# A change to a kernel

A Trainium2 kernel in raw Bass. Each change is traced through the code before it is run; then its result is given, and at the end why.

## The inputs

From the reference program:

~~~python
D_MODEL = 1024
BATCH = 1
SEQ = 256
DEPTH = 1
DEC_BATCH = 8
DEC_SEQ = 16
PAST_LEN = 512
CHUNK = 64
D_CONV_A = D_MODEL
D_CONV_B = D_MODEL
K_A = 3
K_B = 31
N_GROUPS = 4
EXPERTS_PER_GROUP = 8
N_EXPERTS = N_GROUPS * EXPERTS_PER_GROUP
TOP_K_IN_GROUP = 2
D_EXPERT = D_MODEL // 2
RMS_EPS = 1e-6
LN_EPS = 1e-5
SPLITS = (D_CONV_A, 2 * D_CONV_A, 3 * D_CONV_A, 3 * D_CONV_A + D_CONV_B, 3 * D_CONV_A + 2 * D_CONV_B)
IN_COLS = 3 * D_CONV_A + 2 * D_CONV_B + 2 * D_MODEL
kernel_name = "hybrid_shortconv_conformer_hmoe_stream_step"
_drawn_inputs = setup_inputs
def setup_inputs(seed: int = 0) -> dict:
    key = jax.random.key(seed)
    ks = jax.random.split(key, 32)
    f32 = jnp.float32
    nrm = lambda k, shape, s: jax.random.normal(k, shape, f32) * s
    L = DEPTH
    return {
        "x_prompt": nrm(ks[0], (BATCH, SEQ, D_MODEL), 1.0),
        "x_sample": nrm(ks[1], (DEC_BATCH, DEC_SEQ, D_MODEL), 1.0),
        "cache_conv_a": nrm(ks[2], (L, DEC_BATCH, K_A - 1, D_CONV_A), 1.0),
        "cache_conv_b": nrm(ks[3], (L, DEC_BATCH, K_B - 1, D_CONV_B), 1.0),
        "norm1_g": 1.0 + nrm(ks[4], (L, D_MODEL), 0.02),
        "w_in": nrm(ks[5], (L, D_MODEL, IN_COLS), D_MODEL ** -0.5),
        "gate_b": nrm(ks[6], (L, 2 * D_MODEL), 0.02),
        "conv_a_w": nrm(ks[7], (L, K_A, D_CONV_A), K_A ** -0.5),
        "w_out_a": nrm(ks[8], (L, D_CONV_A, D_MODEL), D_CONV_A ** -0.5),
        "conv_b_w": nrm(ks[9], (L, K_B, D_CONV_B), K_B ** -0.5),
        "conv_b_b": nrm(ks[10], (L, D_CONV_B), 0.02),
        "ln_b_g": 1.0 + nrm(ks[11], (L, D_CONV_B), 0.02),
        "ln_b_b": nrm(ks[12], (L, D_CONV_B), 0.02),
        "w_out_b": nrm(ks[13], (L, D_CONV_B, D_MODEL), D_CONV_B ** -0.5),
        "b_out_b": nrm(ks[14], (L, D_MODEL), 0.02),
        "w_o": nrm(ks[15], (L, D_MODEL, D_MODEL), D_MODEL ** -0.5),
        "norm2_g": 1.0 + nrm(ks[16], (L, D_MODEL), 0.02),
        "router_group_w": nrm(ks[17], (L, D_MODEL, N_GROUPS), D_MODEL ** -0.5),
        "router_group_b": nrm(ks[18], (L, N_GROUPS), 0.01),
        "router_expert_w": nrm(ks[19], (L, D_MODEL, N_EXPERTS), D_MODEL ** -0.5),
        "router_expert_b": nrm(ks[20], (L, N_EXPERTS), 0.01),
        "exp_w_gate": nrm(ks[21], (L, N_EXPERTS, D_MODEL, D_EXPERT), D_MODEL ** -0.5),
        "exp_w_up": nrm(ks[22], (L, N_EXPERTS, D_MODEL, D_EXPERT), D_MODEL ** -0.5),
        "exp_w_down": nrm(ks[23], (L, N_EXPERTS, D_EXPERT, D_MODEL), D_EXPERT ** -0.5),
        "final_norm_g": 1.0 + nrm(ks[24], (D_MODEL,), 0.02),
    }
def setup_inputs(seed=0):
    import zlib
    import numpy as np
    out = dict(_drawn_inputs(seed))
    spreads = {}
    factors = {'gate_b': 4.36,
     'ln_b_g': 10.735,
     'ln_b_b': 4.188,
     'b_out_b': 3.543,
     'router_group_b': 14.795,
     'router_expert_b': 11.376,
     'final_norm_g': 8.146,
     'norm2_g': 2.94}
    for name, (base, spread) in spreads.items():
        noise = np.random.default_rng([zlib.crc32(name.encode()), seed]).standard_normal(out[name].shape)
        drawn = base * np.exp(spread * noise) if base else spread * noise
        out[name] = __import__('jax').numpy.asarray(drawn.astype(out[name].dtype))
    for name, factor in factors.items():
        out[name] = (out[name] * factor).astype(out[name].dtype)
    return out
~~~

## The kernel

This version passes the check below. Parts that the changes do not touch are left out, as marked.

~~~python
from contextlib import ExitStack
import concourse.bass as bass
from concourse import mybir
F32 = mybir.dt.float32
F32R = mybir.dt.float32r
I32 = mybir.dt.int32
U32 = mybir.dt.uint32
BF16 = mybir.dt.bfloat16
ALU = mybir.AluOpType
ACT = mybir.ActivationFunctionType
AX = mybir.AxisListType
P = 128
def trunk_program(nc, x_prompt, x_sample, cache_a, cache_b, norm1_g, w_in, gate_b, conv_a_w, w_out_a, conv_b_w,
# ... lines 14 to 16 left out
    D = x_prompt.shape[2]
    NP = x_prompt.shape[1]
    NS, TS = x_sample.shape[0], x_sample.shape[1]
    N = NP + NS * TS
    NT = N // P
    KB = D // P
    KA_TAPS, KB_TAPS = conv_a_w.shape[1], conv_b_w.shape[1]
    HA, HB = KA_TAPS - 1, KB_TAPS - 1
    NE, DE = w_gate.shape[1], w_gate.shape[3]
    NG = group_w.shape[2]
    EPG = NE // NG
    HK = DE // P
    T = 64
    HALF = 512
    RING = 6
    MAX_ITEMS = NE + 2 * N // T
    R = NG + NE
    BIG = 1.0e30
    PA = HA + NP
    SA = HA + TS
    PB, SB = HB + NP, HB + TS
    WA, WB = PA + NS * SA, PB + NS * SB
# ... lines 39 to 42 left out
    NCH = len(CHUNKS)
    GROUPS = []
# ... lines 45 to 55 left out
    AUX = [("vec", 0, "dve")]
    AUX += [("xT", k, "dve") for k in range(KB)]
    AUX += [("ca", 0, "dve")]
    AUX += [("cb", j, "act") for j in range(4)]
# ... lines 60 to 67 stand in the diff
    head = [("b", m, tap) for tap in range(1, HEAD) for m in range(KB // 2, KB)]
    for q, n in ((4, 8), (5, 8), (7, 8)):
        PRODUCTS[q] += [head.pop(0) for _ in range(n)]
# ... lines 71 to 76 left out
    MEAN_AT, VAR_AT, NEW_AT = 13, 14, 9
    def aux(name, j=0):
# ... lines 79 to 86 stand in the diff
        def sem(name):
            return ctx.enter_context(nc.semaphore(name))
        bank = [ctx.enter_context(nc.psum_tensor(f"bank{i}", [P, 512], F32)) for i in range(8)]
        arena_at = -(-nc.sbuf_base // 32) * 32
        arena = sb("arena", [P, RING * 4096])
        same_at = -(-nc.sbuf_base // 32) * 32
        same = sb("same", [P, 4 * KB * N])
# ... lines 94 to 96 left out
        ACTS = 4 * KB * N
# ... lines 98 to 105 left out
        x2T = at("x2T", [P, KB, N], F32, same_at)
# ... lines 107 to 110 left out
        n_tok = at("n_tok", [P, NT, D], F32, same_at + 3 * ACTS)
        merged = at("merged", [P, KB, N], F32, same_at + 3 * ACTS)
        merged_lo = at("merged_lo", [P, KB, N], F32R, same_at + 3 * ACTS)
        x_tok = sb("x_tok", [P, NT, D])
        tails = n_tok[:, :, :].rearrange("p t d -> p (t d)")[:, 0:KB * NS * (HA + HB)].rearrange(
            "p (k n) -> p k n", k=KB)
        ua = sb("ua", [P, KB * WA])
        ub = sb("ub", [P, KB * WB])
        tmp = sb("tmp", [P, HALF // P, N])
        stage = sb("stage", [P, 2, D])
        product = stage[:, :, :].rearrange("p a d -> p (a d)")[:, 0:NPS * N].rearrange("p (s n) -> p s n", s=NPS)
        vec = sb("vec", [P, KB, NV])
# ... lines 123 to 128 stand in the diff
        rbias = sb("rbias", [P, R])[:, :]
        down_rank = sb("down_rank", [P, NE])[:, :]
        table = sb("table", [1, 3 * NE + 2], I32)
        pairs_before = sb("pairs_before", [1, NE + 2])[:, :]
# ... lines 133 to 143 left out
        g2 = ub[:, 0:D]
        gf = ub[:, D:2 * D]
        junk = ub[:, 2 * D:3 * D]
        rw = ub[:, 3 * D:3 * D + KB * R].rearrange("p (k r) -> p k r", k=KB)
# ... lines 148 to 155 left out
        y_sb = stage[:, 0, :]
        diagonal = x2T[:, 0:4, :]
        spread_rows = x2T[:, 4:8, :]
        spread_back = cva[:, 4, :]
# ... lines 160 to 162 left out
        def scratch(n, rows=P):
            a = rt[0:rows, cols[0]:cols[0] + n]
            cols[0] += n
            return a
        x_in = sem("x_in")
# ... lines 168 to 173 stand in the diff
        lo_ready = sem("lo_ready")
        half_done = sem("half_done")
# ... lines 176 to 186 left out
        consts = sem("consts")
        hist_zero = sem("hist_zero")
        ssq_ready = sem("ssq_ready")
        root_in = sem("root_in")
        root_out = sem("root_out")
        normed = sem("normed")
# ... lines 193 to 195 left out
        aux_done = sem("aux_done")
        act_aux = sem("act_aux")
        dve_aux = sem("dve_aux")
# ... lines 199 to 205 left out
        stage_out = [sem(f"stage_out{i}") for i in range(2)]
        tails_ready = sem("tails_ready")
        masks_ready = sem("masks_ready")
        exp_in = sem("exp_in")
        exp_out = sem("exp_out")
        counts_ready = sem("counts_ready")
        tables_ready = sem("tables_ready")
# ... lines 213 to 215 left out
        gathered = sem("gathered")
# ... lines 217 to 225 left out
        y_ready = sem("y_ready")
        slots_ready = sem("slots_ready")
        coefs_ready = sem("coefs_ready")
        diagonal_ready = sem("diagonal_ready")
        own_slot_ready = sem("own_slot_ready")
        back_part = sem("back_part")
        back_ready = sem("back_ready")
# ... lines 233 to 235 left out
        def wait_group_read(eng, g):
            by_act = GROUPS[g][0] in BY_ACT
            n = sum((x[0] in BY_ACT) == by_act for x in GROUPS[:g + 1])
            eng.wait_ge(act_grp if by_act else dve_grp, n)
        def wait_aux_read(eng, a):
            n = sum(x[2] == AUX[a][2] for x in AUX[:a + 1])
            eng.wait_ge(act_aux if AUX[a][2] == "act" else dve_aux, n)
# ... lines 243 to 260 left out
        lg = scratch(NT * R).rearrange("p (i r) -> p i r", i=NT)
        gmax = scratch(NT)
# ... lines 263 to 282 stand in the diff
        nbs = new_b_sample.rearrange("l s h d -> (l s h) d")
        OUT_DST = [new_a_prompt.rearrange("l b h d -> (l b h) d"), new_a_sample.rearrange("l s h d -> (l s h) d"),
# ... lines 285 to 287 left out
        ACT_AUX_NEW = sum(x[2] == "act" for x in AUX[:aux("mean")])
        WO_LAST = [[i for i, x in enumerate(GROUPS) if x == ("Wo", t, NCH - 1)][0] for t in range(NT)]
        XE = bank[0][:, 0:KB * T]
        G, U = bank[1][0:T, :], bank[1][T:2 * T, :]
        HT = bank[2][:, 0:HK * T]
        Y = bank[3]
        def back(t):
            return bank[4 + 2 * (t % 2)], bank[5 + 2 * (t % 2)]
        block = ctx.enter_context(nc.Block())
        @block.sync
# ... lines 298 to 304 stand in the diff
                    sp.wait_ge(lo_ready, u - NW + 1)
                w, c0 = (w_sq[s], half * HALF) if s in w_sq else (w_in_k, SECTION[s] * D + half * HALF)
                sp.dma_start(raw[u % NW][:, :, :], w[:, k0:k0 + UK, c0:c0 + HALF]).then_inc(unit_in[u % NW], 16)
            def expert_weights(e, par, first):
                for c in range(3):
                    slot = 3 * par + c
                    if first:
                        sp.wait_ge(lo_ready, UNITS)
# ... lines 313 to 316 left out
                    dst, src = (deep(slot), w_dn) if c == 2 else (wide(slot), w_gu[c])
# ... lines 318 to 328 left out
        def _(pool):
# ... lines 330 to 332 left out
            pool.iota(own_slot, pattern=[[0, 2]], base=0, channel_multiplier=1,
                      allow_small_or_imprecise_dtypes=True).then_inc(consts, 1)
            pool.affine_select(out=ident[:], in_=ident[:], pattern=[[1, P]], compare_op=ALU.not_equal, fill=1.0,
                               base=0, channel_multiplier=-1).then_inc(consts, 1)
            pool.affine_select(out=before[:], in_=ones[:], pattern=[[1, P]], compare_op=ALU.is_gt, fill=0.0,
                               base=0, channel_multiplier=-1).then_inc(consts, 1)
            pool.iota(iota[:], pattern=[[1, T]], base=0, channel_multiplier=0,
                      allow_small_or_imprecise_dtypes=True).then_inc(consts, 1)
            pool.iota(down_rank, pattern=[[-1, NE]], base=NE, channel_multiplier=0,
# ... lines 342 to 347 stand in the diff
                pool.wait_ge(hi_ready, u + 1)
                if u >= NW:
                    wait_unit_used(pool, u - NW)
                pool.tensor_tensor(w_lo[u % NW][:, :, :], raw[u % NW][:, :, :], w_hi[u % NW][:, :, :].bitcast(F32),
                                   ALU.subtract).then_inc(lo_ready, 1)
            low_part(0)
            low_part(1)
            for q, (s, half) in enumerate(CHUNKS):
# ... lines 356 to 374 left out
                for m in range(4 * half, 4 * half + 4):
# ... lines 376 to 379 left out
                    elif s == "gA":
                        wait_group_read(pool, group("gA", m))
                        pool.tensor_tensor(merged[:, m, :], merged[:, m, :], tmp[:, m % 4, :], ALU.mult)\
                            .then_inc(gate_a_merged, 1)
                    elif s == "Wb":
                        pool.wait_ge(merged_hi_ready, m + 1)
                        pool.tensor_tensor(merged_lo[:, m, :], merged[:, m, :], x_hi[:, m, :].bitcast(F32),
                                           ALU.subtract).then_inc(merged_lo_ready, 1)
            for i in range(NT):
# ... lines 389 to 394 stand in the diff
                    .then_inc(part_ready[2], 1)
        @block.scalar
# ... lines 397 to 403 stand in the diff
            for i in range(NT):
                act.activation(cva[:, :, :].rearrange("p k n -> p (k n)")[:, i * D:(i + 1) * D], x_tok[:, i, :],
                               ACT.Square, accum_out=small[:, i:i + 1]).then_inc(ssq_ready, 1)
            act.wait_ge(root_in, 1)
            act.activation(small[:, 8:8 + NT], small[:, 4:4 + NT], ACT.Sqrt).then_inc(root_out, 1)
            def read_aux(a):
                name, j, eng = AUX[a]
                if eng != "act":
                    return
                b = bank[4 + a % 4]
                act.wait_ge(aux_done, a + 1)
                if name == "cb":
                    t, mh = j // 2, j % 2
                    for m in range(4):
                        dst = ub_k[:, 4 * mh + m, PB:WB].rearrange("p (s n) -> p s n", s=NS)[
                            :, 4 * t:4 * t + 4, 0:HB]
                        src = b[:, m * 4 * HB:(m + 1) * 4 * HB].rearrange("p (s n) -> p s n", s=4)
                        last = act.activation(dst, src, ACT.Copy)
                    last.then_inc(act_aux, 1)
                elif name == "new":
                    t, half = j // 2, j % 2
                    n = OUT_ROWS[t]
                    if t < 2 and half == 0:
                        wait_aux_read(act, aux("ca"))
                    if t >= 2 and half == 0:
                        act.wait_ge(stage_out[t % 2], 16 * (t // 2))
                    act.activation(stage[0:n, t % 2, half * 512:(half + 1) * 512], b[0:n, :], ACT.Copy)\
                       .then_inc(act_aux, 1)
                    if half == 1:
# ... lines 433 to 439 stand in the diff
                act.wait_ge(unit_in[u % NW], 16 * (u // NW + 1))
                if u >= NW:
                    wait_unit_used(act, u - NW)
                act.activation(w_hi[u % NW][:, :, :], raw[u % NW][:, :, :], ACT.Copy).then_inc(hi_ready, 1)
            high_part(0)
            act.wait_ge(dve_aux, 1)
# ... lines 446 to 553 left out
            act.dma_start(g2, norm2_g.to_broadcast([P, D])).then_inc(g_in, 16)
            act.dma_start(gf, final_g.rearrange("(a d) -> a d", a=1).to_broadcast([P, D])).then_inc(g_in, 16)
            act.dma_start(rw[:, :, 0:NG], group_w.rearrange("l (k p) g -> p (l k) g", p=P)).then_inc(rw_in, 16)
            act.dma_start(rw[:, :, NG:R], expert_w.rearrange("l (k p) g -> p (l k) g", p=P)).then_inc(rw_in, 16)
            act.dma_start(rbias[:, 0:NG], group_b.to_broadcast([P, NG])).then_inc(rw_in, 16)
            act.dma_start(rbias[:, NG:R], expert_b.to_broadcast([P, NE])).then_inc(rw_in, 16)
            for i in range(NT):
                wait_group_read(act, WO_LAST[i])
# ... lines 562 to 575 stand in the diff
                act.wait_ge(rest_ready, i + 1)
                act.activation(parts[1][:, i, :], n_tok[:, i, :], ACT.Copy).then_inc(part_ready[1], 1)
            def put_on_diagonals(j, column):
                for i in range(NT):
                    act.activation(diagonal[:, j, i * P:(i + 1) * P], ident[:, :], ACT.Copy, scale=column[:, i:i + 1])\
                       .then_inc(diagonal_ready, 1)
            act.wait_ge(coefs_ready, 1)
            for c in range(2):
# ... lines 584 to 590 stand in the diff
            items = act.value_load(table[0:1, 2 * NE:2 * NE + 1], min_val=NE, max_val=MAX_ITEMS)
            xe_f = xe.rearrange("p k t -> p (k t)")
            act.wait_ge(gathered, 1)
            act.activation(xe_f, XE, ACT.Copy).then_inc(xe_ready, 1)
            with act.Fori(0, items) as i:
# ... lines 596 to 598 left out
                act.activation(hidT.rearrange("p k t -> p (k t)"), HT, ACT.Copy).then_inc(hidT_ready, 1)
                act.wait_ge(gathered, i + 2)
                act.activation(xe_f, XE, ACT.Copy).then_inc(xe_ready, 1)
            last_back = act.value_load(table[0:1, 3 * NE + 1:3 * NE + 2], min_val=NE // 2, max_val=MAX_ITEMS)
            for i in range(NT):
                act.wait_ge(tile_added, last_back * NT + (NT + i + 1))
# ... lines 605 to 611 stand in the diff
                dst = y_prompt[0, i * P:(i + 1) * P, :] if i < NP // P else y_sample.rearrange("s t d -> (s t) d")
                act.dma_start(dst, n_tok[:, i, :]).then_inc(y_out, 16)
            act.wait_ge(y_out, 16 * NT)
            act.wait_ge(stage_out[0], 48)
            act.wait_ge(stage_out[1], 32)
        @block.vector
        def _(dve):
            chain = [0]
            def link(ins):
                chain[0] += 1
                ins.then_inc(dve_chain, 1)
                dve.wait_ge(dve_chain, chain[0])
            def rms_scale(n_ssq, n_root, src, mid, root, inv):
                dve.wait_ge(ssq_ready, n_ssq)
                dve.tensor_scalar(mid, src, 1.0 / D, 1e-6, ALU.mult, ALU.add).then_inc(root_in, 1)
                dve.wait_ge(root_out, n_root)
                link(dve.reciprocal(inv, root))
# ... lines 629 to 632 left out
            def read_aux(a):
                name, j, eng = AUX[a]
                if eng != "dve":
                    return
                b = bank[4 + a % 4]
                dve.wait_ge(aux_done, a + 1)
                if name == "vec":
                    dve.tensor_copy(vec[:, :, :].rearrange("p k v -> p (k v)"), b[:, 0:KB * NV]).then_inc(dve_aux, 1)
                elif name == "xT":
                    dve.wait_ge(dve_aux, 1)
                    dve.wait_ge(x_hi_ready, j + 1)
                    dve.scalar_tensor_tensor(x_lo[:, j, :], b[:, 0:N], vec[:, j, V_N1:V_N1 + 1],
                                             x_hi[:, j, :].bitcast(F32), ALU.mult, ALU.subtract).then_inc(dve_aux, 1)
                elif name == "ca":
                    for m in range(KB):
                        dst = ua_k[:, m, PA:WA].rearrange("p (s n) -> p s n", s=NS)[:, :, 0:HA]
                        src = b[:, m * NS * HA:(m + 1) * NS * HA].rearrange("p (s n) -> p s n", s=NS)
# ... lines 650 to 656 stand in the diff
            ops = [0]
            def conv_b(half, tap):
                for m in range(4 * half, 4 * half + 4):
                    w = vec[:, m, V_CB + tap:V_CB + tap + 1]
                    if half == 1 and tap == HEAD:
                        dve.wait_ge(product_added, product_number("b", m, HEAD - 1))
                    for part, (src, dst) in enumerate(zip(ub_new(m, tap), both(cvb[:, m, :]))):
                        if tap == 0:
                            ins = dve.tensor_scalar(dst, src, w, vec[:, m, V_CBB:V_CBB + 1], ALU.mult, ALU.add)
                        else:
                            if (m, part) in conv_b_at:
                                dve.wait_ge(conv_b_ops, conv_b_at[m, part])
                            ins = dve.scalar_tensor_tensor(dst, src, w, dst, ALU.mult, ALU.add)
# ... lines 670 to 701 left out
            for q, (s, half) in enumerate(CHUNKS):
# ... lines 703 to 729 left out
                if q == VAR_AT:
                    a = aux("var")
                    dve.wait_ge(aux_done, a + 1)
                    dve.tensor_scalar(sq[:, 1, :], bank[4 + a % 4][:, 0:N], 1.0 / D, 1e-5, ALU.mult, ALU.add)\
                       .then_inc(dve_aux, 1)
                    wait_aux_read(dve, a)
                    dve.tensor_copy(small[:, 41:42], small[:, 12:13]).then_inc(root_in, 1)
                    dve.wait_ge(root_out, 2)
# ... lines 738 to 756 stand in the diff
                link(dve.tensor_reduce(best, values, AX.X, ALU.max))
                link(dve.tensor_tensor(ta, values, spread(best, n), ALU.is_equal))
# ... lines 759 to 813 stand in the diff
                       .then_inc(pick_half, 1)
                for i in range(NT):
                    dve.wait_ge(pick_half, pick_base + i + 1)
                    last = dve.scalar_tensor_tensor(pick[:, i, :], iota[:, :], slot_rem[:, 1, i:i + 1],
                                                    pick[:, i, :], ALU.is_equal, ALU.add)
                last.then_inc(picked, 1)
# ... lines 820 to 825 stand in the diff
                    dve.wait_ge(tile_added, c * NT + t + 1)
                    for h in range(2):
# ... lines 828 to 847 stand in the diff
                if c is not None:
                    add_rows(c)
                mine = slice(T, 2 * T) if c is None else slice(0, 2 * T)
# ... lines 851 to 866 left out
            with dve.Fori(0, NE // 2) as pair:
                for side in range(2):
                    n = dve.value_load(table[0:1, bass.ds(pair * 2 + side, 1)], min_val=1, max_val=N // T)
                    first = dve.value_load(table[0:1, bass.ds(pair * 2 + (side + NE), 1)], min_val=0,
                                           max_val=MAX_ITEMS - 1)
                    back_first = dve.value_load(table[0:1, bass.ds(pair * 2 + (side + 2 * NE + 1), 1)], min_val=0,
                                                max_val=MAX_ITEMS - 1)
# ... lines 874 to 880 left out
            last_back = dve.value_load(table[0:1, 3 * NE + 1:3 * NE + 2], min_val=NE // 2, max_val=MAX_ITEMS)
            add_rows(last_back)
            for i in range(NT):
# ... lines 884 to 890 stand in the diff
        @block.tensor
        def _(pe):
            def start_aux(a):
                if a >= 4:
                    wait_aux_read(pe, a - 4)
# ... lines 896 to 903 stand in the diff
            end_aux(last)
            for k in range(KB):
                b = start_aux(aux("xT", k))
                for i in range(NT):
                    pe.wait_ge(normed, i + 1)
                    last = pe.transpose(b[:, i * P:(i + 1) * P], n_tok[:, i, k * P:(k + 1) * P], ident[:, :])
# ... lines 910 to 942 left out
            for q, (s, half) in enumerate(CHUNKS):
# ... lines 944 to 979 left out
                if q == MEAN_AT:
                    pe.wait_ge(conv_b_ops, CONV_B_OPS)
                    b = start_aux(aux("mean"))
                    for k in range(KB):
                        last = pe.matmul(b[:, 0:N], ones[:, :], cvb[:, k, :], start=(k == 0), stop=(k == KB - 1))
                    end_aux(last)
                if q == VAR_AT:
                    pe.wait_ge(squared, KB)
                    b = start_aux(aux("var"))
# ... lines 989 to 1025 stand in the diff
                        for i in range(NT):
                            last = pe.matmul(XE[:, k * T:(k + 1) * T], parts[c][:, i, k * P:(k + 1) * P],
# ... lines 1028 to 1042 stand in the diff
                    last = pe.matmul(b[:, :], spread_back[:, t * P:(t + 1) * P], y_sb[:, h * HALF:(h + 1) * HALF],
                                     start=True, stop=True)
                last.then_inc(combined, 1)
            def item(i, slots, filled, c):
# ... lines 1047 to 1072 left out
                for k in range(HK):
                    for h in range(2):
                        last = pe.matmul(Y[h * T:(h + 1) * T, :], hidT[:, k, :],
                                         deep(slots[2])[:, k, h * HALF:(h + 1) * HALF],
# ... lines 1077 to 1082 stand in the diff
                    n = pe.value_load(table[0:1, bass.ds(e, 1)], min_val=1, max_val=N // T)
                    first = pe.value_load(table[0:1, bass.ds(e + NE, 1)], min_val=0, max_val=MAX_ITEMS - 1)
                    slots = [3 * par + c for c in range(3)]
                    filled = [pair * 16 + 16] * 3
                    back_first = pe.value_load(table[0:1, bass.ds(e + (2 * NE + 1), 1)], min_val=0,
                                               max_val=MAX_ITEMS - 1)
                    if par == 0:
                        with pe.Fori(0, n) as j:
                            item(first + j, slots, filled, back_first + j)
                    else:
# ... lines 1093 to 1102 stand in the diff
        "conv_b_w", "conv_b_b", "ln_b_g", "ln_b_b", "w_out_b", "b_out_b", "w_o", "norm2_g", "router_group_w",
        "router_group_b", "router_expert_w", "router_expert_b", "exp_w_gate", "exp_w_up", "exp_w_down",
# ... lines 1105 to 1122 left out
~~~

## The check

Each version is built for the chip and then run in the instruction-level simulator with its race detector on. The run must end, and the outputs must be finite and agree with the reference within bounds. A version can fail by a data race, a semaphore race, a deadlock, NaN or inf, wrong values, a read of memory that it has not written, or a refusal by the build. The simulator fills memory that was never written with NaN and refuses most reads of bytes that still belong to an earlier tile. The race detector takes semaphore waits and drains, with what follows from them, as order. Queue order serves between TensorE's matmuls and transposes, except in the row-tile case below; on another engine it does not order a compute instruction's write after an earlier compute instruction's read, whatever the distance. It also counts as data races, when nothing orders them, two engines on one PSUM bank and 32-partition quadrant, reads included; two matmuls from different row tiles of one tiling mode into one bank and quadrant; and two Pool instructions in which different Q7 cores both read or both write the same 16 partitions, the cores being counted from each operand's start partition. A wait on an engine's compute instruction covers its earlier compute instructions. Most reads of SBUF or PSUM bytes last written under another tensor's name are refused, padding included.

## Change 1, to the kernel above

~~~diff
--- before.py
+++ after.py
@@ -60,8 +60,9 @@
     OUT_TILES = ["ap", "as", "bp", "bs0", "bs1"]
     AUX += [("new", j, "act") for j in range(2 * len(OUT_TILES))]
     AUX += [("mean", 0, "dve"), ("var", 0, "dve")]
-    AUX += [("x2T", k, "act" if k % 2 else "dve") for k in range(KB)]
-    AUX += [("logit", 0, "dve"), ("pos", 0, "dve"), ("table", 0, "dve")]
+    AUX += [("x2T", j, "act" if j % 2 else "dve") for j in range(2 * NT)]
+    AUX += [("logit", i, "dve") for i in range(NT)]
+    AUX += [("pos", 0, "dve"), ("table", 0, "dve")]
     AUX += [("spread", j, "act") for j in range(4)]
     HEAD = 7
     PRODUCTS = {q: [] for q in range(NCH)}
@@ -79,8 +80,8 @@
         return AUX.index([a for a in AUX if a[0] == name and a[1] == j][0])
     V_N1, V_GATE, V_CA, V_CB = 0, 1, 3, 3 + KA_TAPS
     V_CBB = V_CB + KB_TAPS
-    V_LNG, V_LNB, V_BO = V_CBB + 1, V_CBB + 2, V_CBB + 3
-    NV = V_BO + 1
+    V_LNG, V_LNB, V_BO, V_N2 = V_CBB + 1, V_CBB + 2, V_CBB + 3, V_CBB + 4
+    NV = V_N2 + 1
     with ExitStack() as ctx:
         def sb(name, shape, dt=F32):
             return ctx.enter_context(nc.sbuf_tensor(name, shape, dt))
@@ -123,6 +124,10 @@
         ident = sb("ident", [P, P])
         ones = sb("ones", [P, P])
         before = sb("before", [P, P])
+        ones_b = sb("ones_b", [P, P], BF16)
+        before_b = sb("before_b", [P, P], BF16)
+        table_sums = sb("table_sums", [NE, 2 * NE + 1], BF16)
+        steps = sb("steps", [NE, N // T - 1])
         iota = sb("iota", [P, T])
         small = sb("small", [P, 48])
         own_slot = small[:, 46:48]
@@ -168,6 +173,7 @@
         vec_in = sem("vec_in")
         cache_in = sem("cache_in")
         rw_in = sem("rw_in")
+        rw_scaled = sem("rw_scaled")
         g_in = sem("g_in")
         unit_in = [sem(f"unit_in{i}") for i in range(NW)]
         hi_ready = sem("hi_ready")
@@ -263,20 +269,22 @@
         ghot = scratch(NT * NG).rearrange("p (i g) -> p i g", i=NT)
         gexp = scratch(NT * NG).rearrange("p (i g) -> p i g", i=NT)
         le = scratch(NT * NE).rearrange("p (i e) -> p i e", i=NT)
-        hot = [scratch(NT * NE).rearrange("p (i e) -> p i e", i=NT) for _ in range(2)]
+        hots = scratch(2 * NT * NE).rearrange("p (c i e) -> p c i e", c=2, i=NT)
+        hot = [hots[:, c] for c in range(2)]
+        hot_slots = scratch(2 * NT * NE).rearrange("p (c i e) -> p c i e", c=2, i=NT)
+        both_b = scratch(NT * NE // 2).bitcast(BF16).rearrange("p (i e) -> p i e", i=NT)
+        ntile_b = scratch(P // 2, NE).bitcast(BF16)
         t0 = scratch(NT * NE).rearrange("p (i e) -> p i e", i=NT)
         t1 = scratch(NT * NE).rearrange("p (i e) -> p i e", i=NT)
-        both_hot = scratch(NT * NE).rearrange("p (i e) -> p i e", i=NT)
         top = [scratch(NT) for _ in range(2)]
         dexp = scratch(NT)
         coef = [scratch(NT) for _ in range(2)]
         psum_g = scratch(NT)
-        slot_f = [scratch(NT) for _ in range(2)]
+        slot_f = scratch(2 * NT).rearrange("p (c i) -> p c i", c=2)
         slot_rem = scratch(2 * NT).rearrange("p (c i) -> p c i", c=2)
         cnt = scratch(1, NE)
-        ntile = scratch(1, NE)
-        ntile_b = scratch(P, NE)
-        prefix = scratch(2 * NE + 1, NE)
+        more = scratch(1, NE)
+        more_each = scratch(N // T - 1, NE)
         base_slot = scratch(NE)
         assert cols[0] <= 4 * N
         OUT_ROWS = [HA, NS * HA, HB, NS // 2 * HB, NS // 2 * HB]
@@ -298,7 +306,7 @@
         def _(sp):
             sp.dma_start(x_tok[:, 0:NP // P, :], x_prompt[0].rearrange("(i p) d -> p i d", p=P)).then_inc(x_in, 16)
             sp.dma_start(x_tok[:, NP // P, :], x_sample.rearrange("s t d -> (s t) d")).then_inc(x_in, 16)
-            sp.wait_ge(vec_in, 16 * 8)
+            sp.wait_ge(vec_in, 16 * 9)
             for u in range(UNITS):
                 (s, half), k0 = CHUNKS[u // 2], u % 2 * UK
                 if u >= NW:
@@ -342,6 +350,13 @@
                       allow_small_or_imprecise_dtypes=True).then_inc(consts, 1)
             pool.iota(pairs_before.rearrange("a (p s) -> a p s", s=2), pattern=[[1, NE // 2 + 1], [1, 2]], base=0,
                       channel_multiplier=0, allow_small_or_imprecise_dtypes=True).then_inc(consts, 1)
+            pool.iota(steps[:], pattern=[[T, N // T - 1]], base=T, channel_multiplier=0,
+                      allow_small_or_imprecise_dtypes=True).then_inc(consts, 1)
+            pool.wait_ge(consts, 9)
+            for dst, src in ((ones_b[:], ones[:]), (before_b[:], before[:]), (table_sums[:, 0:NE], ident[0:NE, 0:NE]),
+                             (table_sums[:, NE:2 * NE], before[0:NE, 0:NE]),
+                             (table_sums[:, 2 * NE:], ones[0:NE, 0:1])):
+                pool.tensor_copy(dst, src).then_inc(consts, 1)
             pool.memset(ua_k[:, :, 0:HA], 0.0).then_inc(hist_zero, 1)
             pool.memset(ub_k[:, :, 0:HB], 0.0).then_inc(hist_zero, 1)
             def low_part(u):
@@ -389,6 +404,9 @@
                 pool.wait_ge(part_ready[0], i + 1)
                 pool.tensor_tensor(n_tok[:, i, :], n_tok[:, i, :], parts[0][:, i, :], ALU.subtract)\
                     .then_inc(rest_ready, 1)
+            pool.wait_ge(stage_out[0], 48)
+            pool.memset(y_sb, 0.0).then_inc(y_ready, 1)
+            pool.memset(spread_back, 0.0).then_inc(back_ready, 1)
             for i in range(NT):
                 pool.wait_ge(part_ready[1], i + 1)
                 pool.tensor_tensor(parts[2][:, i, :], n_tok[:, i, :], parts[1][:, i, :], ALU.subtract)\
@@ -397,7 +415,7 @@
         def _(act):
             rows = [(V_N1, norm1_g), (V_GATE, gate_b.rearrange("l (a d) -> (l a) d", d=D)),
                     (V_CA, conv_a_w.rearrange("l k d -> (l k) d")), (V_CB, conv_b_w.rearrange("l k d -> (l k) d")),
-                    (V_CBB, conv_b_b), (V_LNG, ln_b_g), (V_LNB, ln_b_b), (V_BO, b_out_b)]
+                    (V_CBB, conv_b_b), (V_LNG, ln_b_g), (V_LNB, ln_b_b), (V_BO, b_out_b), (V_N2, norm2_g)]
             for r, src in rows:
                 act.dma_start(stage[r:r + src.shape[0], 0, :], src).then_inc(vec_in, 16)
             act.wait_ge(x_in, 32)
@@ -433,7 +451,9 @@
                         wait_aux_read(act, a)
                         act.dma_start(OUT_DST[t], stage[0:n, t % 2, :]).then_inc(stage_out[t % 2], 16)
                 elif name == "x2T":
-                    act.activation(x2T[:, j, :], b[:, 0:N], ACT.Copy).then_inc(act_aux, 1)
+                    t, h = j // 2, j % 2
+                    act.activation(x2T[:, 4 * h:4 * h + 4, t * P:(t + 1) * P],
+                                   b[:, :].rearrange("p (k n) -> p k n", k=4), ACT.Copy).then_inc(act_aux, 1)
                 elif name == "spread":
                     act.activation(spread_rows[:, j, :], b[:, 0:N], ACT.Copy).then_inc(act_aux, 1)
             def high_part(u):
@@ -562,14 +582,13 @@
                 if i:
                     act.wait_ge(ssq_ready, NT + i)
                 act.activation(junk, x_tok[:, i, :], ACT.Square, accum_out=small[:, i:i + 1]).then_inc(ssq_ready, 1)
-            act.wait_ge(root_in, 3)
-            act.activation(small[:, 8:8 + NT], small[:, 4:4 + NT], ACT.Sqrt).then_inc(root_out, 1)
-            for a in range(aux("x2T", 0), aux("logit")):
-                read_aux(a)
-            for i in range(NT):
-                act.wait_ge(aux_done, aux("x2T", KB - 1) + 1)
+                act.wait_ge(root_in, 3 + i)
+                act.activation(small[:, 8 + i:9 + i], small[:, 4 + i:5 + i], ACT.Sqrt).then_inc(root_out, 1)
+                read_aux(aux("x2T", 2 * i + 1))
+            for i in range(NT):
+                act.wait_ge(normed, NT + i + 1)
                 act.activation(parts[0][:, i, :], n_tok[:, i, :], ACT.Copy).then_inc(part_ready[0], 1)
-            act.wait_ge(exp_in, 1)
+            act.wait_ge(exp_in, 2)
             act.activation(gexp, gexp, ACT.Exp).then_inc(exp_out, 1)
             act.activation(dexp, dexp, ACT.Exp).then_inc(exp_out, 1)
             for i in range(NT):
@@ -584,7 +603,7 @@
                 put_on_diagonals(c, coef[c])
             act.wait_ge(slots_ready, 1)
             for c in range(2):
-                put_on_diagonals(2 + c, slot_f[c])
+                put_on_diagonals(2 + c, slot_f[:, c, :])
             for j in range(4):
                 read_aux(aux("spread", j))
             act.wait_ge(tables_ready, 2)
@@ -605,7 +624,7 @@
                 if i:
                     act.wait_ge(ssq_ready, 2 * NT + i)
                 act.activation(junk, x_tok[:, i, :], ACT.Square, accum_out=small[:, 16 + i:17 + i]).then_inc(ssq_ready, 1)
-                act.wait_ge(root_in, 4 + i)
+                act.wait_ge(root_in, 3 + NT + i)
                 act.activation(small[:, 24 + i:25 + i], small[:, 20 + i:21 + i], ACT.Sqrt).then_inc(root_out, 1)
             for i in range(NT):
                 act.wait_ge(normed, 2 * NT + i + 1)
@@ -650,7 +669,9 @@
                         last = dve.tensor_copy(dst, src)
                     last.then_inc(dve_aux, 1)
                 elif name == "x2T":
-                    dve.tensor_copy(x2T[:, j, :], b[:, 0:N]).then_inc(dve_aux, 1)
+                    t, h = j // 2, j % 2
+                    dve.tensor_copy(x2T[:, 4 * h:4 * h + 4, t * P:(t + 1) * P],
+                                    b[:, :].rearrange("p (k n) -> p k n", k=4)).then_inc(dve_aux, 1)
             for a in range(aux("ca")):
                 read_aux(a)
             conv_b_at = {}
@@ -738,19 +759,27 @@
                     link(dve.reciprocal(sq[:, 2, :], sq[:, 0, :]))
                     for k in range(KB):
                         dve.tensor_tensor(cvb[:, k, :], cvb[:, k, :], sq[:, 2, :], ALU.mult).then_inc(scaled, 1)
-            rms_scale(2 * NT, 3, small[:, 0:NT], small[:, 4:4 + NT], small[:, 8:8 + NT], small[:, 12:12 + NT])
+            dve.wait_ge(rw_in, 64)
+            link(dve.tensor_tensor(rw, rw, vec[:, :, V_N2:V_N2 + 1].to_broadcast([P, KB, R]), ALU.mult))
+            dve.tensor_copy(small[:, 37:38], small[:, 12:13]).then_inc(rw_scaled, 1)
+            for i in range(NT):
+                wait_group_read(dve, WO_LAST[i])
+                dve.wait_ge(ssq_ready, NT + i + 1)
+                dve.tensor_scalar(small[:, 4 + i:5 + i], small[:, i:i + 1], 1.0 / D, 1e-6, ALU.mult, ALU.add)\
+                   .then_inc(root_in, 1)
+                dve.wait_ge(root_out, 3 + i)
+                link(dve.reciprocal(small[:, 32 + i:33 + i], small[:, 8 + i:9 + i]))
+                read_aux(aux("x2T", 2 * i))
             dve.wait_ge(g_in, 32)
             for i in range(NT):
-                dve.scalar_tensor_tensor(n_tok[:, i, :], x_tok[:, i, :], small[:, 12 + i:13 + i], g2,
+                dve.scalar_tensor_tensor(n_tok[:, i, :], x_tok[:, i, :], small[:, 32 + i:33 + i], g2,
                                          ALU.mult, ALU.mult).then_inc(normed, 1)
-            for a in range(aux("x2T", 0), aux("logit")):
-                read_aux(a)
-            dve.wait_ge(rw_in, 64)
-            a = aux("logit")
-            dve.wait_ge(aux_done, a + 1)
-            link(dve.tensor_tensor(lg, bank[4 + a % 4][:, 0:NT * R].rearrange("p (i r) -> p i r", i=NT),
-                                   rbias.unsqueeze(1).to_broadcast([P, NT, R]), ALU.add))
-            dve.tensor_copy(small[:, 42:43], small[:, 12:13]).then_inc(dve_aux, 1)
+            for i in range(NT):
+                a = aux("logit", i)
+                dve.wait_ge(aux_done, a + 1)
+                dve.scalar_tensor_tensor(lg[:, i, :], bank[4 + a % 4][:, 0:R], small[:, 32 + i:33 + i], rbias,
+                                         ALU.mult, ALU.add).then_inc(dve_aux, 1)
+            wait_aux_read(dve, aux("logit", NT - 1))
             def spread(col, n):
                 return col.unsqueeze(2).to_broadcast([P, NT, n])
             def first_max(values, n, best, hot_out, ta):
@@ -759,55 +788,37 @@
                 link(dve.tensor_tensor(ta, ta, down_rank[:, 0:n].unsqueeze(1).to_broadcast([P, NT, n]), ALU.mult))
                 link(dve.tensor_reduce(psum_g, ta, AX.X, ALU.max))
                 link(dve.tensor_tensor(hot_out, ta, spread(psum_g, n), ALU.is_equal))
-            dve.wait_ge(consts, 8)
+            dve.wait_ge(consts, 14)
             first_max(lg[:, :, 0:NG], NG, gmax, ghot, t0[:, :, 0:NG])
-            link(dve.tensor_tensor(gexp, lg[:, :, 0:NG], spread(gmax, NG), ALU.subtract))
             gpen = t1[:, :, 0:NG]
             link(dve.tensor_scalar(gpen, ghot, BIG, -BIG, ALU.mult, ALU.add))
-            for i in range(NT):
-                gh = ghot[:, i, :].unsqueeze(2).to_broadcast([P, NG, EPG])
-                gp = gpen[:, i, :].unsqueeze(2).to_broadcast([P, NG, EPG])
-                lei = le[:, i, :].rearrange("p (g e) -> p g e", g=NG)
-                link(dve.tensor_tensor(lei, lg[:, i, NG:R].rearrange("p (g e) -> p g e", g=NG), gh, ALU.mult))
-                link(dve.tensor_tensor(lei, lei, gp, ALU.add))
+            link(dve.tensor_tensor(le.rearrange("p i (g e) -> p i g e", g=NG),
+                                   lg[:, :, NG:R].rearrange("p i (g e) -> p i g e", g=NG),
+                                   gpen.unsqueeze(3).to_broadcast([P, NT, NG, EPG]), ALU.add))
             first_max(le, NE, top[0], hot[0], t0)
-            link(dve.tensor_scalar(t1, hot[0], -BIG, None, ALU.mult))
-            link(dve.tensor_tensor(le, le, t1, ALU.add))
+            link(dve.scalar_tensor_tensor(le, hot[0], -BIG, le, ALU.mult, ALU.add))
             first_max(le, NE, top[1], hot[1], t0)
+            dve.tensor_tensor(both_b, hot[0], hot[1], ALU.add).then_inc(masks_ready, 1)
+            dve.tensor_tensor(gexp, lg[:, :, 0:NG], spread(gmax, NG), ALU.subtract).then_inc(exp_in, 1)
             dve.tensor_tensor(dexp, top[1], top[0], ALU.subtract).then_inc(exp_in, 1)
-            dve.tensor_tensor(both_hot, hot[0], hot[1], ALU.add).then_inc(masks_ready, 1)
-            dve.wait_ge(exp_out, 2)
-            link(dve.tensor_reduce(psum_g, gexp, AX.X, ALU.add))
-            link(dve.tensor_scalar(coef[1], dexp, 1.0, None, ALU.add))
-            link(dve.tensor_tensor(coef[1], coef[1], psum_g, ALU.mult))
-            link(dve.reciprocal(coef[0], coef[1]))
-            link(dve.tensor_tensor(coef[1], dexp, coef[0], ALU.mult))
-            dve.tensor_copy(small[:, 45:46], small[:, 12:13]).then_inc(coefs_ready, 1)
             a = aux("pos")
             b = bank[4 + a % 4]
             dve.wait_ge(aux_done, a + 1)
             link(dve.tensor_copy(cnt, b[0:NE, NT * NE:NT * NE + 1]))
-            link(dve.tensor_scalar(ntile, cnt, float(T), 1.0, ALU.is_gt, ALU.add))
-            for j in range(2, N // T):
-                link(dve.scalar_tensor_tensor(ntile, cnt, float(j * T), ntile, ALU.is_gt, ALU.add))
-            dve.tensor_scalar(ntile_b, ones[0:NE, :], ntile[:, 0:1], None, ALU.mult).then_inc(counts_ready, 1)
-            link(dve.tensor_copy(t0, b[:, 0:NT * NE].rearrange("p (i e) -> p i e", i=NT)))
-            dve.tensor_copy(small[:, 43:44], small[:, 12:13]).then_inc(dve_aux, 1)
+            link(dve.tensor_scalar(more_each, steps[:], cnt, None, ALU.is_lt))
+            link(dve.tensor_reduce(more, more_each, AX.X, ALU.add))
+            dve.tensor_scalar(ntile_b, ones[0:NE, :], more, 1.0, ALU.mult, ALU.add).then_inc(counts_ready, 1)
+            dve.tensor_copy(t0, b[:, 0:NT * NE].rearrange("p (i e) -> p i e", i=NT)).then_inc(dve_aux, 1)
             a = aux("table")
             b = bank[4 + a % 4]
             dve.wait_ge(aux_done, a + 1)
-            link(dve.tensor_scalar(base_slot, b[:, 2 * NE + 1:3 * NE + 1], float(T), None, ALU.mult))
-            dve.tensor_copy(table[:, 0:2 * NE + 1], b[0:1, 0:2 * NE + 1]).then_inc(tables_ready, 1)
-            dve.tensor_tensor(table[:, 2 * NE + 1:], b[0:1, NE:2 * NE + 1], pairs_before[:, 0:NE + 1],
-                              ALU.subtract)\
-               .then_inc(tables_ready, 1)
-            link(dve.tensor_tensor(t0, t0, base_slot.unsqueeze(1).to_broadcast([P, NT, NE]), ALU.add))
-            for c in range(2):
-                link(dve.tensor_tensor(t1, t0, hot[c], ALU.mult))
-                link(dve.tensor_reduce(slot_f[c], t1, AX.X, ALU.add))
-                link(dve.tensor_copy(slot_rem[:, c, :], slot_f[c]))
-            dve.tensor_copy(small[:, 44:45], small[:, 12:13]).then_inc(slots_ready, 1)
-            dve.tensor_copy(small[:, 38:39], small[:, 12:13]).then_inc(dve_aux, 1)
+            wait_aux_read(dve, aux("pos"))
+            link(dve.scalar_tensor_tensor(t0, b[:, NE:2 * NE].unsqueeze(1).to_broadcast([P, NT, NE]), float(T), t0,
+                                          ALU.mult, ALU.add))
+            link(dve.tensor_tensor(hot_slots, hots, t0.unsqueeze(1).to_broadcast([P, 2, NT, NE]), ALU.mult))
+            link(dve.tensor_reduce(slot_rem, hot_slots, AX.X, ALU.add))
+            dve.tensor_copy(slot_f, slot_rem).then_inc(slots_ready, 1)
+            dve.wait_ge(slots_ready, 1)
             def pick_tokens(pick_base, pick_n):
                 for i in range(NT):
                     dve.tensor_scalar(pick[:, i, :], iota[:, :], slot_rem[:, 0, i:i + 1], None, ALU.is_equal)\
@@ -820,6 +831,18 @@
                 dve.wait_ge(picked, pick_n + 1)
                 dve.tensor_scalar(slot_rem, slot_rem, -float(T), None, ALU.add).then_inc(rem_ready, 1)
                 dve.wait_ge(rem_ready, pick_n + 1)
+            pick_tokens(0, 0)
+            dve.tensor_copy(table[:, 0:2 * NE + 1], b[0:1, 0:2 * NE + 1]).then_inc(tables_ready, 1)
+            dve.tensor_tensor(table[:, 2 * NE + 1:], b[0:1, NE:2 * NE + 1], pairs_before[:, 0:NE + 1],
+                              ALU.subtract).then_inc(tables_ready, 1)
+            dve.wait_ge(tables_ready, 2)
+            dve.tensor_copy(small[:, 38:39], small[:, 12:13]).then_inc(dve_aux, 1)
+            dve.wait_ge(exp_out, 2)
+            link(dve.tensor_reduce(psum_g, gexp, AX.X, ALU.add))
+            link(dve.tensor_scalar(coef[1], dexp, 1.0, None, ALU.add))
+            link(dve.tensor_tensor(coef[1], coef[1], psum_g, ALU.mult))
+            link(dve.reciprocal(coef[0], coef[1]))
+            dve.tensor_tensor(coef[1], dexp, coef[0], ALU.mult).then_inc(coefs_ready, 1)
             def add_rows(c):
                 for t in range(NT):
                     dve.wait_ge(combined, c * NT + t + 1)
@@ -828,20 +851,14 @@
                         xs = x_tok[:, t, h * HALF:(h + 1) * HALF]
                         last = dve.tensor_tensor(xs, back(t)[h][:, :], xs, ALU.add)
                     last.then_inc(tile_added, 1)
-            dve.wait_ge(tables_ready, 2)
-            dve.wait_ge(stage_out[0], 48)
-            dve.memset(y_sb, 0.0).then_inc(y_ready, 1)
-            dve.memset(spread_back, 0.0).then_inc(back_ready, 1)
+            dve.wait_ge(gathered, 1)
+            pick_tokens(NT, 1)
             dve.tensor_copy(small[:, 39:40], small[:, 12:13]).then_inc(tile_added, NT)
             wait_aux_read(dve, aux("spread", 3))
             upper = own_slot[T:2 * T, 1:2]
             dve.tensor_scalar(upper, upper, -float(T), None, ALU.add).then_inc(own_slot_ready, 1)
             dve.memset(own_slot[T:2 * T, 0:1], -BIG).then_inc(own_slot_ready, 1)
             dve.memset(own_slot[0:T, 1:2], -BIG).then_inc(own_slot_ready, 1)
-            items = dve.value_load(table[0:1, 2 * NE:2 * NE + 1], min_val=NE, max_val=MAX_ITEMS)
-            pick_tokens(0, 0)
-            dve.wait_ge(gathered, 1)
-            pick_tokens(NT, 1)
             def item(i, side, c):
                 dve.wait_ge(sig_ready, i + 1)
                 dve.tensor_tensor(hid, U, sig, ALU.mult).then_inc(hid_ready, 1)
@@ -884,7 +901,7 @@
                 dve.wait_ge(ssq_ready, 2 * NT + i + 1)
                 dve.tensor_scalar(small[:, 20 + i:21 + i], small[:, 16 + i:17 + i], 1.0 / D, 1e-6, ALU.mult, ALU.add)\
                    .then_inc(root_in, 1)
-                dve.wait_ge(root_out, 4 + i)
+                dve.wait_ge(root_out, 3 + NT + i)
                 link(dve.reciprocal(small[:, 28 + i:29 + i], small[:, 24 + i:25 + i]))
                 dve.scalar_tensor_tensor(n_tok[:, i, :], x_tok[:, i, :], small[:, 28 + i:29 + i], gf,
                                          ALU.mult, ALU.mult).then_inc(normed, 1)
@@ -896,8 +913,8 @@
                 return bank[4 + a % 4]
             def end_aux(ins):
                 ins.then_inc(aux_done, 1)
-            pe.wait_ge(consts, 8)
-            pe.wait_ge(vec_in, 16 * 8)
+            pe.wait_ge(consts, 14)
+            pe.wait_ge(vec_in, 16 * 9)
             b = start_aux(aux("vec"))
             for m in range(KB):
                 last = pe.transpose(b[:, m * NV:(m + 1) * NV], stage[0:NV, 0, m * P:(m + 1) * P], ident[0:NV, 0:NV])
@@ -989,37 +1006,36 @@
                     for k in range(KB):
                         last = pe.matmul(b[:, 0:N], ones[:, :], sq[:, k, :], start=(k == 0), stop=(k == KB - 1))
                     end_aux(last)
-            for k in range(KB):
-                b = start_aux(aux("x2T", k))
-                for i in range(NT):
-                    pe.wait_ge(normed, NT + i + 1)
-                    last = pe.transpose(b[:, i * P:(i + 1) * P], n_tok[:, i, k * P:(k + 1) * P], ident[:, :])
+            for a in range(aux("x2T", 0), aux("logit", 0)):
+                t, h = AUX[a][1] // 2, AUX[a][1] % 2
+                b = start_aux(a)
+                wait_group_read(pe, WO_LAST[t])
+                for k in range(4):
+                    last = pe.transpose(b[:, k * P:(k + 1) * P], x_tok[:, t, (4 * h + k) * P:(4 * h + k + 1) * P],
+                                        ident[:, :])
                 end_aux(last)
-            for a in (aux("x2T", KB - 1), aux("x2T", KB - 2)):
-                wait_aux_read(pe, a)
-            pe.wait_ge(rw_in, 64)
-            b = start_aux(aux("logit"))
-            for i in range(NT):
+            pe.wait_ge(rw_scaled, 1)
+            for i in range(NT):
+                b = start_aux(aux("logit", i))
+                for h in range(2):
+                    wait_aux_read(pe, aux("x2T", 2 * i + h))
                 for k in range(KB):
-                    last = pe.matmul(b[:, i * R:(i + 1) * R], x2T[:, k, i * P:(i + 1) * P], rw[:, k, :],
+                    last = pe.matmul(b[:, 0:R], x2T[:, k, i * P:(i + 1) * P], rw[:, k, :],
                                      start=(k == 0), stop=(k == KB - 1))
-            end_aux(last)
+                end_aux(last)
             pe.wait_ge(masks_ready, 1)
             b = start_aux(aux("pos"))
             for i in range(NT):
                 for j in range(i + 1):
-                    pe.matmul(b[:, i * NE:(i + 1) * NE], before[:, :] if j == i else ones[:, :], both_hot[:, j, :],
+                    pe.matmul(b[:, i * NE:(i + 1) * NE], before_b[:, :] if j == i else ones_b[:, :], both_b[:, j, :],
                               start=(j == 0), stop=(j == i))
             for j in range(NT):
-                last = pe.matmul(b[0:NE, NT * NE:NT * NE + 1], both_hot[:, j, :], ones[:, 0:1],
+                last = pe.matmul(b[0:NE, NT * NE:NT * NE + 1], both_b[:, j, :], ones_b[:, 0:1],
                                  start=(j == 0), stop=(j == NT - 1))
             end_aux(last)
             pe.wait_ge(counts_ready, 1)
             b = start_aux(aux("table"))
-            pe.matmul(b[0:1, 0:NE], ntile, ident[0:NE, 0:NE], start=True, stop=True)
-            pe.matmul(b[0:1, NE:2 * NE], ntile, before[0:NE, 0:NE], start=True, stop=True)
-            pe.matmul(b[0:1, 2 * NE:2 * NE + 1], ntile, ones[0:NE, 0:1], start=True, stop=True)
-            end_aux(pe.matmul(b[:, 2 * NE + 1:3 * NE + 1], ntile_b, before[0:NE, 0:NE], start=True, stop=True))
+            end_aux(pe.matmul(b[:, 0:2 * NE + 1], ntile_b, table_sums[:, :], start=True, stop=True))
             def gather(blocks):
                 for k in blocks:
                     for c in range(3):
@@ -1028,15 +1044,15 @@
                                              pick[:, i, :], start=(c == 0 and i == 0), stop=(c == 2 and i == NT - 1))
                 if KB - 1 in blocks:
                     last.then_inc(gathered, 1)
-            for j in range(4):
-                pe.wait_ge(diagonal_ready, (j + 1) * NT)
-                b = start_aux(aux("spread", j))
-                end_aux(pe.matmul(b[:, 0:N], ones[:, :], diagonal[:, j, :], start=True, stop=True))
             pe.wait_ge(picked, 1)
             for part in part_ready:
                 pe.wait_ge(part, NT)
             wait_group_read(pe, len(GROUPS) - 1)
             gather(range(KB))
+            for j in range(4):
+                pe.wait_ge(diagonal_ready, (j + 1) * NT)
+                b = start_aux(aux("spread", j))
+                end_aux(pe.matmul(b[:, 0:N], ones[:, :], diagonal[:, j, :], start=True, stop=True))
             def combine(t, c):
                 pe.wait_ge(tile_added, c * NT + (NT, NT - 1, NT + 1)[t])
                 for h, b in enumerate(back(t)):
@@ -1077,6 +1093,8 @@
                                          start=(k == 0), stop=(k == HK - 1))
                 last.then_inc(down_done, 1)
             pe.wait_ge(tables_ready, 2)
+            items = pe.value_load(table[0:1, 2 * NE:2 * NE + 1], min_val=NE, max_val=MAX_ITEMS)
+            last_back = pe.value_load(table[0:1, 3 * NE + 1:3 * NE + 2], min_val=NE // 2, max_val=MAX_ITEMS)
             with pe.Fori(0, NE // 2) as pair:
                 for par in range(2):
                     e = pair * 2 + par
@@ -1093,10 +1111,8 @@
                         item(first, slots, filled, None)
                         with pe.If(n > 1), pe.Fori(1, n) as j:
                             item(first + j, slots, filled, back_first + j)
-            items = pe.value_load(table[0:1, 2 * NE:2 * NE + 1], min_val=NE, max_val=MAX_ITEMS)
             pe.wait_ge(y_ready, items + 1)
             pe.wait_ge(back_ready, items + 1)
-            last_back = pe.value_load(table[0:1, 3 * NE + 1:3 * NE + 2], min_val=NE // 2, max_val=MAX_ITEMS)
             for t in range(NT):
                 combine(t, last_back)
 _INS = ["x_prompt", "x_sample", "cache_conv_a", "cache_conv_b", "norm1_g", "w_in", "gate_b", "conv_a_w", "w_out_a",
~~~

### Trace

1. Hunks in order.
 - AUX: x2T becomes 6 entries by tile and half, logit becomes 3.
 - V_N2 column, NV 42.
 - New SBUF: ones_b, before_b, table_sums, steps.
 - Semaphore rw_scaled.
 - Scratch: hots, hot_slots, both_b, ntile_b bf16, more, more_each; slot_f is one tensor.
 - SP waits vec_in 144.
 - Pool: steps iota, consts wait 9, five bf16 copies, memsets of y_sb and spread_back.
 - ACT: ninth vec row; x2T read by halves; Sqrt per tile; parts[0] waits on normed; exp_in 2; root_in numbers.
 - DVE: rw scaling, inverse in small 32..34, logits per tile, router reordered, table from one matmul, first pick early, coefs late, memsets removed.
 - PE: transposes of x_tok, three logit groups, bf16 counts, one table matmul, gather before spread, value_loads moved.

2. Numbers. N=384, NT=3, KB=8, NE=32, R=36. AUX before: x2T 26..33, logit 34, pos 35, table 36, spread 37..40. After: x2T 26..31, logit 32..34, and the rest unchanged. Banks `4 + a % 4`: x2T 6,7,4,5,6,7; logit 4,5,6; pos 7; table 4; spread 5,6,7,4.

3. Do the DVE counts still match? Through var there are 12 DVE entries. x2T 0,2,4 give 15, the logits 18, pos 19, table 20. The increments are one in each `read_aux(aux("x2T", 2 * i))`, one per logit, one on the t0 copy and one on small 38. ACT has 14 before x2T, then 17, then 21 after spread. Both agree with wait_aux_read.

4. Can the tile loop deadlock? PE's 26 and 27 wait for "new" reads, 28 and 29 for mean and var, 30 for DVE's 26, 31 for ACT's 27. DVE i=0 waits the Wo group, ssq 4, posts root_in 3, and waits root_out 3. ACT squares, waits root_in 3, posts, then reads 27. DVE then reads 26. The middle trip uses root_in 4, the last 5. The final norm waits 3+3+i = 6,7,8, which follow the five earlier increments. No cycle appears.

5. Is x2T written too early over bytes that Wo still reads? Tile 0's write waits aux_done of a transpose placed after the whole chunk loop. The Trainium skill (TensorE) states that MATMULs start and complete in program order, so every Wo matmul is over. x_tok is complete for PE through `wait_group_read(pe, WO_LAST[t])`. Later x_tok writes follow `combined`, a PE completion after the transposes.

6. Is the norm algebra right? rw is multiplied by norm2_g per channel, with rw_in 64 waited and the result linked before rw_scaled. The logit is psum * small[32+i] + rbias, which is (x·inv·g)W + b. The scalar is [P,1], there is one PSUM input, and the reciprocals are linked. vec width is 8*42 = 336 ≤ 512, and the source rows 0..41 of stage are all loaded under the nine-DMA wait.

7. parts[0] no longer waits for the last transpose. n_tok[i] is complete at `normed, NT + i + 1`, and PE does not read n_tok in this phase. Pool's in-place subtract waits part_ready[0]. n_tok overwrites merged_lo only after Wo, which DVE reaches through the tile loop. The placement of parts is left out.

8. Consts. The passing code's 8 plus the steps iota make 9, then five copies make 14. Pool itself waits 9 before the copies, which covers its select outputs. Every copy starts at partition 0, so the cores agree. DVE and PE wait 14.

9. Router. `le = lg + gpen`, with gpen 0 or -1e30, keeps the group's logits. The operand has three free dimensions, as does hot_slots. The second mask is the same sum fused. both_b holds 0 or 1, exact in bf16; fp32 PSUM holds counts up to 384. steps = 64,128,...,320 and `is_lt` cnt gives the same five tests as before; ntile_b adds 1, up to 6, exact. cnt, more_each and more are linked.

10. Table. table_sums is [ident | before | ones], 65 columns. ntile_b broadcasts the counts over 128 rows, so columns 32..63 hold the exclusive prefix in every row and column 64 the total. Table columns 65..97 come from 33 PSUM columns. t0 is guarded by wait 19. slot_rem is linked and slot_f is waited before the first pick changes slot_rem. Scratch sums to 988 columns from lg on, against 968 before, limit 1536; the starting column is left out.

11. exp. gexp and dexp each raise exp_in and ACT waits 2; gexp is read again only after exp_out 2. coef[0] is linked, and coef[1] carries coefs_ready.

12. Gather now precedes spread. Gather needs picked 1, the parts and the last group. ACT's parts[1] needs Pool's rest and, in ACT's order, exp_in 2; Pool's memsets need stage_out[0] 48, issued in the chunk loop. DVE posts coefs before it waits gathered. Spread then gets its diagonals; 40 waits table read 20, posted after both table writes. This chain ends.

13. Memsets moved to Pool. y_sb: stage slot 0 has been drained by three DMAs. spread_back is cva block 4, whose earlier users are ordered through normed and part_ready[0]. Could DVE write spread_back before Pool does? For item 0 side 0, `add_rows(c)` waits `combined`, and the remaining writes follow it. That combine's y_ready and back_ready waits are in omitted lines; the printed final combine has them.

14. Removed DVE waits: tables_ready is still waited before table is read, and the removed `items` has no printed DVE user. PE loads items and last_back after tables_ready 2.

15. Space, bytes per partition, padded to 32: arena 98304, same 49152, x_tok 12288, ua 12864, ub 20928, tmp 6144, stage 8192, vec 1344, three P×P 1536, bf16 pair 512, table_sums 160, steps 32, iota 256, small 192, rbias 160, down_rank 128, table 416, pairs 160. The sum is 212768. The Trainium skill's SBUF page leaves about 208 KiB, 212992. The printed sum fits only narrowly; tensors in omitted lines and the starting base are unseen, so this stays a real risk without being shown.

16. Weighing: no printed line gives a race, a cycle or a wrong value. The riskiest new access is Pool's memset of y_sb and spread_back, closed by stage_out[0] 48 and the combined wait. The tight space and the hidden aliases hold the confidence down. The forecast is a pass, with a build refusal for space as the main alternative.

Verdict before the run: it passes the check (chance of passing: 71 in 100).

### Result

The version passed the check.

## Why change 1 passed

A near version failed with a data race:

~~~text
RaceCondition: Single-core race (core 0)
READ(tmp) without proper synchronization with prior op WRITE(tmp) which is DVE instruction #582, but this READ is only synchronized with DVE instructions through #581.
Prior Instruction I-2437 : DVE TensorTensor out=[dt.float32@tmp_set+925:[[1536, 128], [1, 3]]] in=[dt.float32@tmp_set+922:[[1536, 128], [1, 3]], dt.float32@tmp_set+919:[[1536, 128], [1, 3]]] op=AluOpType.subtract  update:S[exp_in]++1
Current Instruction I-1158 : ACT Activation out=[dt.float32@tmp_set+925:[[1536, 128], [1, 3]]] in=[dt.float32@tmp_set+925:[[1536, 128], [1, 3]], 0, 1, 0] func=ActivationFunctionType.Exp  update:S[exp_out]++1
~~~

From that version to this one:

~~~diff
--- before.py
+++ after.py
@@ -589,5 +589,5 @@
                 act.wait_ge(normed, NT + i + 1)
                 act.activation(parts[0][:, i, :], n_tok[:, i, :], ACT.Copy).then_inc(part_ready[0], 1)
-            act.wait_ge(exp_in, 1)
+            act.wait_ge(exp_in, 2)
             act.activation(gexp, gexp, ACT.Exp).then_inc(exp_out, 1)
             act.activation(dexp, dexp, ACT.Exp).then_inc(exp_out, 1)
~~~

Change 1 alters how ACT learns that its Exp inputs are ready. Before it, gexp's subtract was wrapped in `link(...)`, so DVE waited for it. Later only dexp's subtract raised exp_in, and `act.wait_ge(exp_in, 1)` covered both.

Now two neighbouring DVE instructions raise it: gexp's takes it to 1 and dexp's to 2. No wait stands between them. `act.wait_ge(exp_in, 2)` therefore needs both completions before ACT overwrites either tensor in place.

The near version kept the wait at 1. Its message names I-2437, `top[1] - top[0]` written at column 925 with update `S[exp_in]++1`, DVE instruction #582. It also names I-1158, ACT's Exp on those same three columns. That read was ordered only through #581, which fits the preceding gexp subtract. The scratch sizes add up to 925 columns ahead of dexp when lg starts at column 0.

The deciding rule comes from the message and the code: a wait value reached by one engine's compute instructions covers the increments needed to reach it and that engine's earlier compute instructions, not a later producer. Other moved orders also have printed closers, such as `wait_aux_read(dve, aux("pos"))` and `dve.wait_ge(slots_ready, 1)`.

On a chip. No chip run of this version is shown, and a pass in the simulator leaves that open.

The trace in hindsight. The forecast was right. Step 11 decided it: both subtracts raise exp_in and ACT waits for 2. The recount gives 988 scratch columns, 212768 printed bytes, and root_in values 3, 4, 5 and then 6, 7, 8, as stated.

The pass settles that the build finds space, which step 15 left open. The near version's columns also put lg at column 0, so the 988 columns fit in 1536. Step 13's combine waits inside the item loop, and step 12's placement of the three stage_out[0] DMAs in the chunk loop, rested partly on left-out lines.

To carry over. When a linked producer loses its link and gets its own increment on a semaphore that a later producer also raises, recount the consumer's wait so that it includes the last producer it reads from.
